# Final gated-projection output stage: column passes widened from four of 256 to two of 512, with weights loaded piecewise by a generator

A Trainium2 kernel in Tile, reviewed for correctness before it was run.

## The reference

~~~python
import jax, jax.numpy as jnp
from jax import lax
import numpy as np
D_MODEL = 1024
BATCH = 1
SEQ = 1024
DEPTH = 2
N_MIXERS = 2
N_MLA_LAYERS = (DEPTH + 1) // 2
N_GMLP_LAYERS = DEPTH // 2
MLA_HEADS = 8
QK_NOPE_DIM = 128
QK_ROPE_DIM = 64
V_HEAD_DIM = 128
Q_LORA_RANK = 384
KV_LORA_RANK = 256
ROPE_BASE = 10000.0
Q_BLOCK = 128
GMLP_CHUNK = 128
GMLP_HALF = 2 * D_MODEL
GMLP_GROUPS = 8
GMLP_GROUP_DIM = GMLP_HALF // GMLP_GROUPS
D_FF = 4 * D_MODEL
PLE_DIM = 256
NORM_EPS = 1e-6
MAX_POS_OFFSET = 4096
kernel_name = "hybrid_mla_chunked_gmlp_trunk"
def rms_norm(x, g):
    xf = x.astype(jnp.float32)
    y = xf * lax.rsqrt(jnp.mean(xf * xf, axis=-1, keepdims=True) + NORM_EPS)
    return (y * g.astype(jnp.float32)).astype(x.dtype)
def layer_norm(x, g, b):
    xf = x.astype(jnp.float32)
    mu = jnp.mean(xf, axis=-1, keepdims=True)
    xc = xf - mu
    y = xc * lax.rsqrt(jnp.mean(xc * xc, axis=-1, keepdims=True) + NORM_EPS)
    return (y * g.astype(jnp.float32) + b.astype(jnp.float32)).astype(x.dtype)
def rope_cos_sin(positions):
    inv_freq = ROPE_BASE ** (-(jnp.arange(0, QK_ROPE_DIM, 2, dtype=jnp.float32) / QK_ROPE_DIM))
    ang = positions.astype(jnp.float32)[..., None] * inv_freq
    return jnp.cos(ang), jnp.sin(ang)
def apply_rope(x, cos, sin):
    x1, x2 = jnp.split(x.astype(jnp.float32), 2, axis=-1)
    return jnp.concatenate([x1 * cos - x2 * sin, x2 * cos + x1 * sin], axis=-1).astype(x.dtype)
def mla_mixer(hn, cos, sin, w_down, q_lora_g, kv_lora_g, w_uq, w_ukv,
              q_nope_g, q_rope_g, k_nope_g, k_rope_g, w_out):
    B, S, _ = hn.shape
    H = MLA_HEADS
    lat = hn @ w_down
    c_q, c_kv, k_rope = jnp.split(lat, [Q_LORA_RANK, Q_LORA_RANK + KV_LORA_RANK], axis=-1)
    c_q = rms_norm(c_q, q_lora_g)
    c_kv = rms_norm(c_kv, kv_lora_g)
    q = (c_q @ w_uq).reshape(B, S, H, QK_NOPE_DIM + QK_ROPE_DIM)
    q_nope, q_rope = jnp.split(q, [QK_NOPE_DIM], axis=-1)
    kv = (c_kv @ w_ukv).reshape(B, S, H, QK_NOPE_DIM + V_HEAD_DIM)
    k_nope, v = jnp.split(kv, [QK_NOPE_DIM], axis=-1)
    q_nope = rms_norm(q_nope, q_nope_g)
    q_rope = apply_rope(rms_norm(q_rope, q_rope_g), cos[:, :, None], sin[:, :, None])
    k_nope = rms_norm(k_nope, k_nope_g)
    k_rope = apply_rope(rms_norm(k_rope, k_rope_g), cos, sin)
    scale = (QK_NOPE_DIM + QK_ROPE_DIM) ** -0.5
    outs = []
    for j in range(S // Q_BLOCK):
        q0 = j * Q_BLOCK
        kend = q0 + Q_BLOCK
        s = (jnp.einsum('bqhd,bkhd->bhqk', q_nope[:, q0:kend], k_nope[:, :kend])
             + jnp.einsum('bqhr,bkr->bhqk', q_rope[:, q0:kend], k_rope[:, :kend]))
        s = s.astype(jnp.float32) * scale
        causal = jnp.arange(kend)[None, :] <= (q0 + jnp.arange(Q_BLOCK))[:, None]
        s = jnp.where(causal, s, -jnp.inf)
        pr = jax.nn.softmax(s, axis=-1).astype(v.dtype)
        outs.append(jnp.einsum('bhqk,bkhd->bqhd', pr, v[:, :kend]))
    o = jnp.concatenate(outs, axis=1).reshape(B, S, H * V_HEAD_DIM)
    return o @ w_out
def gmlp_mixer(hn, w_in, ln_g, ln_b, w_s, b_s, w_out):
    B, S, _ = hn.shape
    z = jax.nn.gelu(hn @ w_in)
    u, v = jnp.split(z, 2, axis=-1)
    v = layer_norm(v, ln_g, ln_b)
    v = v.reshape(B, S // GMLP_CHUNK, GMLP_CHUNK, GMLP_GROUPS, GMLP_GROUP_DIM)
    mask = jnp.tril(jnp.ones((GMLP_CHUNK, GMLP_CHUNK), dtype=w_s.dtype))
    ws = w_s * mask
    sv = jnp.einsum('gts,bnsgd->bntgd', ws, v) + b_s.T[None, None, :, :, None]
    y = u * sv.reshape(B, S, GMLP_HALF)
    return y @ w_out
def setup_inputs(seed: int = 0) -> dict:
    key = jax.random.key(seed)
    ks = iter(jax.random.split(key, 40))
    def nrm(shape, scale):
        return jax.random.normal(next(ks), shape, dtype=jnp.float32) * scale
    def gain(shape):
        return 1.0 + nrm(shape, 0.02)
    nA, nB, D = N_MLA_LAYERS, N_GMLP_LAYERS, D_MODEL
    x = nrm((BATCH, SEQ, D), 1.0)
    p = nrm((DEPTH, BATCH, SEQ, PLE_DIM), 1.0)
    offs = jax.random.randint(next(ks), (BATCH, 1), 0, MAX_POS_OFFSET, dtype=jnp.int32)
    positions = offs + jnp.arange(SEQ, dtype=jnp.int32)[None, :]
    down_w = Q_LORA_RANK + KV_LORA_RANK + QK_ROPE_DIM
    return {
        "x": x,
        "p": p,
        "positions": positions,
        "norm_mix": gain((DEPTH, D)),
        "norm_ffn": gain((DEPTH, D)),
        "norm_ple": gain((DEPTH, D)),
        "mla_w_down": nrm((nA, D, down_w), D ** -0.5),
        "mla_q_lora_g": gain((nA, Q_LORA_RANK)),
        "mla_kv_lora_g": gain((nA, KV_LORA_RANK)),
        "mla_w_uq": nrm((nA, Q_LORA_RANK, MLA_HEADS * (QK_NOPE_DIM + QK_ROPE_DIM)), Q_LORA_RANK ** -0.5),
        "mla_w_ukv": nrm((nA, KV_LORA_RANK, MLA_HEADS * (QK_NOPE_DIM + V_HEAD_DIM)), KV_LORA_RANK ** -0.5),
        "mla_q_nope_g": gain((nA, QK_NOPE_DIM)),
        "mla_q_rope_g": gain((nA, QK_ROPE_DIM)),
        "mla_k_nope_g": gain((nA, QK_NOPE_DIM)),
        "mla_k_rope_g": gain((nA, QK_ROPE_DIM)),
        "mla_w_out": nrm((nA, MLA_HEADS * V_HEAD_DIM, D), 0.5 * (MLA_HEADS * V_HEAD_DIM) ** -0.5),
        "gmlp_w_in": nrm((nB, D, 2 * GMLP_HALF), D ** -0.5),
        "gmlp_ln_g": gain((nB, GMLP_HALF)),
        "gmlp_ln_b": nrm((nB, GMLP_HALF), 0.02),
        "gmlp_w_s": nrm((nB, GMLP_GROUPS, GMLP_CHUNK, GMLP_CHUNK), GMLP_CHUNK ** -0.5),
        "gmlp_b_s": 1.0 + nrm((nB, GMLP_GROUPS, GMLP_CHUNK), 0.1),
        "gmlp_w_out": nrm((nB, GMLP_HALF, D), 0.5 * GMLP_HALF ** -0.5),
        "ffn_w_up": nrm((DEPTH, D, D_FF), D ** -0.5),
        "ffn_w_down": nrm((DEPTH, D_FF, D), 0.5 * D_FF ** -0.5),
        "ple_w_gate": nrm((DEPTH, D, D), D ** -0.5),
        "ple_w_proj": nrm((DEPTH, PLE_DIM, D), PLE_DIM ** -0.5),
    }
def reference(x, p, positions, norm_mix, norm_ffn, norm_ple,
              mla_w_down, mla_q_lora_g, mla_kv_lora_g, mla_w_uq, mla_w_ukv,
              mla_q_nope_g, mla_q_rope_g, mla_k_nope_g, mla_k_rope_g, mla_w_out,
              gmlp_w_in, gmlp_ln_g, gmlp_ln_b, gmlp_w_s, gmlp_b_s, gmlp_w_out,
              ffn_w_up, ffn_w_down, ple_w_gate, ple_w_proj):
    cos, sin = rope_cos_sin(positions)
    h = x
    for i in range(DEPTH):
        hn = rms_norm(h, norm_mix[i])
        j = i // N_MIXERS
        if i % N_MIXERS == 0:
            mix = mla_mixer(hn, cos, sin, mla_w_down[j], mla_q_lora_g[j], mla_kv_lora_g[j],
                            mla_w_uq[j], mla_w_ukv[j], mla_q_nope_g[j], mla_q_rope_g[j],
                            mla_k_nope_g[j], mla_k_rope_g[j], mla_w_out[j])
        else:
            mix = gmlp_mixer(hn, gmlp_w_in[j], gmlp_ln_g[j], gmlp_ln_b[j],
                             gmlp_w_s[j], gmlp_b_s[j], gmlp_w_out[j])
        h = h + mix
        hn = rms_norm(h, norm_ffn[i])
        h = h + jnp.square(jax.nn.relu(hn @ ffn_w_up[i])) @ ffn_w_down[i]
        hn = rms_norm(h, norm_ple[i])
        h = h + jax.nn.sigmoid(hn @ ple_w_gate[i]) * (p[i] @ ple_w_proj[i])
    return h
_first_inputs = setup_inputs
def setup_inputs(seed=0):
    import zlib
    import numpy as np
    out = dict(_first_inputs(seed))
    spreads = {}
    factors = {'norm_mix': 8.0,
     'norm_ffn': 3.982,
     'norm_ple': 8.0,
     'mla_q_lora_g': 8.0,
     'mla_kv_lora_g': 8.0,
     'mla_q_nope_g': 8.0,
     'mla_q_rope_g': 8.0,
     'mla_k_nope_g': 8.0,
     'mla_k_rope_g': 8.0,
     'gmlp_ln_g': 8.0,
     'gmlp_ln_b': 8.0}
    for name, (base, spread) in spreads.items():
        noise = np.random.default_rng([zlib.crc32(name.encode()), seed]).standard_normal(out[name].shape)
        drawn = base * np.exp(spread * noise) if base else spread * noise
        out[name] = __import__('jax').numpy.asarray(drawn.astype(out[name].dtype))
    for name, factor in factors.items():
        out[name] = (out[name] * factor).astype(out[name].dtype)
    return out
_narrow_inputs = setup_inputs
def setup_inputs(seed=0):
    out = dict(_narrow_inputs(seed))
    wider = {'norm_ple': 12.0, 'gmlp_ln_g': 3.8, 'gmlp_ln_b': 3.84, 'gmlp_b_s': 4.32}
    for name, times in wider.items():
        mean = out[name].mean()
        out[name] = (mean + times * (out[name] - mean)).astype(out[name].dtype)
    return out
_drawn_inputs = setup_inputs
def setup_inputs(seed=0):
    import zlib
    import numpy as np
    out = dict(_drawn_inputs(seed))
    spreads = {}
    factors = {}
    for name, (base, spread) in spreads.items():
        noise = np.random.default_rng([zlib.crc32(name.encode()), seed]).standard_normal(out[name].shape)
        drawn = base * np.exp(spread * noise) if base else spread * noise
        out[name] = __import__('jax').numpy.asarray(drawn.astype(out[name].dtype))
    for name, factor in factors.items():
        out[name] = (out[name] * factor).astype(out[name].dtype)
    return out
~~~

## The kernel before

This version passed the check below.

Parts that the change does not touch are left out, as marked.

~~~python
from contextlib import ExitStack
import concourse.bass as bass
import concourse.tile as tile
from concourse import mybir
from concourse.masks import make_identity
from concourse._compat import with_exitstack
F32 = mybir.dt.float32
F32R = mybir.dt.float32r
BF16 = mybir.dt.bfloat16
I32 = mybir.dt.int32
AF = mybir.ActivationFunctionType
ALU = mybir.AluOpType
AX = mybir.AxisListType
P = 128
T = 1024
D = 1024
KT = D // P
NB = T // P
H = 8
ND = 128
RD = 64
QL = 384
KL = 256
LAT = QL + KL + RD
FF = 4096
GH = 2048
EPS = 1e-6
SCALE = (ND + RD) ** -0.5
NEG = -1e30
QB, PB = 2, 2
LEAD = 16
LNEXP = "natural_log_exp_and_others"
HALF_PI = 1.5707963267948966
TWO_PI = 6.283185307179586
@with_exitstack
def trunk(ctx: ExitStack, tc: tile.TileContext, I, out):
    nc = tc.nc
    V, S, G, PE = nc.vector, nc.scalar, nc.gpsimd, nc.tensor
    const = ctx.enter_context(tc.tile_pool(name="const", bufs=1))
    pa = ctx.enter_context(tc.tile_pool(name="pa", bufs=2))
    ph = ctx.enter_context(tc.tile_pool(name="ph", bufs=8))
    pw = ctx.enter_context(tc.tile_pool(name="pw", bufs=8))
    pr = ctx.enter_context(tc.tile_pool(name="pr", bufs=4))
    pt = ctx.enter_context(tc.tile_pool(name="pt", bufs=4))
    pb = ctx.enter_context(tc.tile_pool(name="pb", bufs=1))
    ps = ctx.enter_context(tc.tile_pool(name="ps", bufs=2, space=bass.MemoryType.PSUM))
    pd = ctx.enter_context(tc.tile_pool(name="pd", bufs=1, space=bass.MemoryType.DRAM))
    def psg(name):
        return ps.tile([P, 1024], F32, tag="g", name=name, bufs=2)
    def pso(name):
        return ps.tile([P, 512], F32, tag="o", name=name, bufs=4)
    def tmp(name, shape=None, dt=F32):
        return pt.tile(shape or [P, 1024], dt, tag="t", name=name)
# ... lines 54 to 57 left out
    idf = const.tile([P, P], F32, name="idf")
    make_identity(nc, idf)
    onesr = const.tile([P, P], F32R, name="onesr")
    epst = const.tile([P, 1], F32, name="epst")
# ... lines 62 to 65 left out
    G.memset(const.tile([P, LEAD], F32, name="lead"), 0.0)
    NG = 3 * 2 * KT + 2
    gT = const.tile([P, NG], F32, name="gT")
    gqk = const.tile([P, 1], F32, name="gqk")
    def gains_in(pool, parts, name, eng):
        nr = sum(n for _, n in parts)
        raw = pool.tile([nr, P], F32, name=f"graw{name}")
# ... lines 73 to 85 left out
    cnt = [0]
    def split(hi, lo, src):
        S.copy(hi, src)
        V.tensor_tensor(lo, src, f32(hi), op=ALU.subtract)
    def load_block(w, k0, f0, nk=4, nf=256):
        cnt[0] += 1
        i = cnt[0]
        raw = pr.tile([P, nk, nf], F32, tag="raw", name=f"raw{i}")
        nc.sync.dma_start(raw, w[k0 * P:(k0 + nk) * P, f0:f0 + nf].rearrange("(k p) f -> p k f", p=P))
        hi = pw.tile([P, nk, nf], F32R, tag="w", name=f"wh{i}")
        lo = pw.tile([P, nk, nf], F32R, tag="w", name=f"wl{i}")
        split(hi, lo, raw)
        return hi, lo
    def load_packed(w, k0, f0, nk, nf):
        cnt[0] += 1
        i = cnt[0]
        raw = pr.tile([P, nk, nf], F32, tag="raw", name=f"raw{i}")
        nc.sync.dma_start(raw, w[k0 * P:(k0 + nk) * P, f0:f0 + nf].rearrange("(k p) f -> p k f", p=P))
        both = pw.tile([P, 2, nk, nf], F32R, tag="w", name=f"wb{i}")
# ... lines 105 to 107 left out
    CS = [slice(0, 512), slice(512, T)]
# ... lines 109 to 136 left out
    class Norm:
# ... lines 138 to 146 left out
        def add_split(self, k, c, hk):
            n = f"{self.name}_{k}{c}"
            hi = phn.tile([P, 512], F32R, tag="hn", name=f"{n}h")
            lo = phn.tile([P, 512], F32R, tag="hn", name=f"{n}l")
# ... lines 151 to 153 left out
        def add_square(self, k, c, hk):
            n = f"{self.name}_{k}{c}"
            if self.acc is None:
                self.acc = pb.tile([P, T], F32, tag="acc", name=f"{self.name}_acc")
# ... lines 158 to 178 left out
        def roots(self, *chunks):
            if self.rb is None:
                self.rb = pb.tile([P, T], F32, tag="rb", name=f"{self.name}_rb")
# ... lines 182 to 197 left out
        def tokens(self, c, pp=None):
            if self.r is None:
                self.r = const.tile([P, NB], F32, tag="rtok", name=f"{self.name}_r")
# ... lines 201 to 205 left out
    class NormX(Norm):
        def __init__(self, name, gains, place):
# ... lines 208 to 210 left out
            self.hpark = pd.tile([KT, P, T], F32, name=f"{name}_hpark")
# ... lines 212 to 246 left out
        def square(self, k, h):
            if self.acc is None:
                self.acc = pb.tile([P, T], F32, tag="acc", name=f"{self.name}_acc")
# ... lines 250 to 255 left out
    def part(pool, tag, shape, name, idx):
        if name not in tiles:
            tiles[name] = pool.tile(shape, F32R, tag=tag, name=name)
        return tiles[name][:, idx]
    def single(name, c, q):
        return tuple(phn.tile([P, 512], F32R, tag="hn", name=f"{name}{c}{q}{x}") for x in "hl")
    def halved(name, c, q):
        t = part(pb, "pth" if q < 2 else "ptl", [P, 2, 2, 512], f"{name}{c}_{q // 2}", q % 2)
        return t[:, 0], t[:, 1]
    def whole(name, c, q):
        t = part(pa, "a", [P, 4, 2, 512], f"{name}{c}", q)
        return t[:, 0], t[:, 1]
# ... lines 268 to 271 left out
    def wino_weights(w, n):
# ... lines 273 to 275 left out
        for g in range(2):
            r = pr.tile([P, KT, P], F32, tag="raw", name=f"{name}r{g}")
# ... lines 278 to 281 left out
        def new(what):
# ... lines 283 to 285 left out
            return pool.tile([P, 2, 4, P], F32R, tag=tag, name=f"{name}{what}")
# ... lines 287 to 290 left out
        def sums(x):
            pool, tag = (pb, {"a": "acc", "b": "rb"}[x]) if n == 0 else (ph, "h")
            s = pool.tile([P, 2, 4, P], F32, tag=tag, name=f"{name}s{x}")
# ... lines 294 to 309 left out
    PRODUCTS = [("B21", "y"), ("B11", "x"), ("T1", "z"), ("T2", "x"), ("B22", "z"), ("T3", "x"), ("T4", "x")]
    OPENS = {0, 1, 2}
    def product_x(o, t, xs, first, qs=range(4)):
        for q in qs:
            hi, lo = xs[q]
            wh, wl = t[:, 0, q], t[:, 1, q]
            st = first and q == 0
            for l, r, x, y in ((wh, hi, st, False), (wh, lo, False, False), (wl, hi, False, q == 3)):
                PE.matmul(o, l, r, start=x, stop=y, skip_group_check=not first)
    def wino_up(w, F, nrm, first, h, nm, out, side):
        nfp = F // 256
        gens = {0: first[0], 1: wino_weights(w, 1)}
# ... lines 322 to 411 left out
    NS = FF // 512
    def ffn(i, nrm, h0, nxt, late, first, h=None):
        up, down = I["ffn_w_up"][i], I["ffn_w_down"][i]
        apark = pd.tile([FF // P, P, T], F32, name=f"f{i}_apark")
        def out(k, row):
            nc.sync.dma_start(apark[k], row)
        def slice_in(s):
            rhs = []
            if s % 2:
                ah, al = (pa.tile([P, 4, T], F32R, tag="a", name=f"f{i}_a{x}{s}") for x in "hl")
            for k in range(4):
                raw = pr.tile([P, T], F32, tag="raw", name=f"f{i}ar{s}{k}")
# ... lines 424 to 427 left out
                else:
                    row = []
                    for c in range(2):
                        hi, lo = (phn.tile([P, 512], F32R, tag="hn", name=f"f{i}a{s}{k}{c}{x}") for x in "hl")
# ... lines 432 to 444 left out
        for s in range(NS):
# ... lines 446 to 449 left out
            def step(j):
                if s == 0:
                    h.append(ph.tile([P, T], F32, tag="h", name=f"f{i}h{j}"))
# ... lines 453 to 460 left out
        return h
    def down_slice(w, k0, rhs, h, name, nxt, seq=False, before=None, after=None):
        bl = None
        for q in range(4):
# ... lines 465 to 478 left out
    def up_first(w):
        gen, ready = [], []
        def after(j):
            if j == 3:
                gen.append(wino_weights(w, 0))
            if j in (4, 5, 6):
                ready.append(next(gen[0]))
        return gen, ready, after
    def down_sweeps(w, k0, rhs, h, name, nxt, late):
        for c in range(2):
            for j in range(KT):
                bl = [load_packed(w, k0, j * P, 4, P)]
                for u, cs in gemm(bl, rhs, 0, f"{name}{j}{c}", only=c):
                    V.tensor_tensor(h[j][:, cs], u, h[j][:, cs], op=ALU.add)
                nxt.add(j, c, h[j][:, CS[c]])
                if c == 1:
                    if j == 1:
                        nxt.halve(0)
                    if j == 3:
                        nxt.sums(0, pso(f"{name}st"))
                        nxt.roots(0)
                        late()
    def p_split(i):
        pth = pb.tile([P, 2, T], F32R, tag="pth", name=f"pth{i}")
        ptl = pb.tile([P, 2, T], F32R, tag="ptl", name=f"ptl{i}")
        for hf in range(2):
            raw = pr.tile([P, 4, 256], F32, tag="raw", name=f"praw{i}{hf}")
            nc.sync.dma_start(raw, I["p"][i, 0, hf * 512:(hf + 1) * 512, :].rearrange("(b p) f -> p b f", p=P))
            for k in range(2):
                pp = pso(f"pp{i}{hf}{k}")
                for b in range(4):
                    PE.transpose(pp[:, b * P:(b + 1) * P], raw[:, b, k * P:(k + 1) * P], idf)
                split(pth[:, k, CS[hf]], ptl[:, k, CS[hf]], pp)
        return pth, ptl
    def ple(i, h, nrm, nxt, pth, ptl):
        wg, wp = I["ple_w_gate"][i], I["ple_w_proj"][i]
        sig = [pa.tile([P, 4, T], F32, tag="a", name=f"sig{i}{j}") for j in range(2)]
        def gate(j, c):
            bl = [load_block(wg, 0, j * P, nk=8, nf=P)]
            for u, cs in gemm(bl, nrm.hn, 0, f"pg{i}{j}{c}", only=c):
                if j == 0 and c == 1:
                    nrm.finish(1, psg(f"pst{i}")[:, :512])
                sg = sig[j // 4][:, j % 4, cs]
                V.tensor_tensor(sg, u, nrm.rb[:, cs], op=ALU.mult)
                S.activation(sg, sg, AF.Sigmoid)
        wj = {}
        def proj(j, c):
            if c == 0:
                wj[j] = [load_packed(wp, 0, j * P, 2, P)]
            for u, cs in gemm(wj[j], rhs, 0, f"pj{i}{j}{c}", only=c):
                sg = sig[j // 4][:, j % 4, cs]
                V.tensor_tensor(sg, u, sg, op=ALU.mult)
# ... lines 531 to 534 left out
        rhs = chunked(pth, ptl, 2)
        for j in range(KT):
            gate(j, 0)
        for j in range(KT):
            proj(j, 0)
            gate(j, 1)
            if j > 0:
                proj(j - 1, 1)
        proj(KT - 1, 1)
    def load_cols(w, f0, name, slots):
        nf = 256 if slots == "w" else 512
        if slots == "w":
            parts = [tuple(pw.tile([P, 4, 256], F32R, tag="w", name=f"{name}{x}{j}") for x in "hl") for j in range(2)]
            ks = [0, 4]
        elif slots == "a":
            dst = [pa.tile([P, 8, 512], F32R, tag="a", name=f"{name}{x}") for x in "hl"]
            parts = [(dst[0][:, 2 * j:2 * j + 2], dst[1][:, 2 * j:2 * j + 2]) for j in range(4)]
            ks = [0, 2, 4, 6]
        else:
            dst = [pb.tile([P, 4, 512], F32R, tag=f"pt{x}", name=f"{name}{x}") for x in "hl"]
            parts = [(dst[0][:, 2 * j:2 * j + 2], dst[1][:, 2 * j:2 * j + 2]) for j in range(2)]
            parts += [tuple(pw.tile([P, 2, 512], F32R, tag="w", name=f"{name}{x}{j}") for x in "hl") for j in range(2)]
            ks = [4, 6, 0, 2]
        for k0, (hi, lo) in zip(ks, parts):
            nk = hi.shape[1]
            raw = pr.tile([P, nk, nf], F32, tag="raw", name=f"{name}r{k0}")
            nc.sync.dma_start(raw, w[k0 * P:(k0 + nk) * P, f0:f0 + nf].rearrange("(k p) f -> p k f", p=P))
            split(hi, lo, raw)
            yield [(k0 + k, hi[:, k], lo[:, k]) for k in range(nk)]
    def gmlp(h, nrm, nxt, after):
        w_in, w_out = I["gmlp_w_in"][0], I["gmlp_w_out"][0]
        vpark = pd.tile([NB, P, GH], F32, name="vpark")
        vst = tmp("vst", [P, NB, 5, 6])
        def proj_mm(o, w, b):
            c, bs = b // 4, slice((b % 4) * P, (b % 4 + 1) * P)
            for x, (k, wh, wl) in enumerate(w):
                rh, rl = nrm.hn[k][c]
                mm(o, rh[:, bs], wh, x == 0, False)
                mm(o, rh[:, bs], wl, False, False)
                mm(o, rl[:, bs], wh, False, x == KT - 1)
        def spatial_weights():
            wr = pr.tile([P, 8, P], F32, tag="raw", name="wsraw")
            nc.sync.dma_start(wr, I["gmlp_w_s"][0].rearrange("g t s -> t g s"))
            G.affine_select(out=wr, in_=wr, compare_op=ALU.is_ge, fill=0.0, base=0,
                            pattern=[[0, 8], [-1, P]], channel_multiplier=1)
            wsh = pb.tile([P, 8, P], F32R, tag="acc", name="wsh")
            wsl = pb.tile([P, 8, P], F32R, tag="rb", name="wsl")
            for hf in range(2):
                pp = pso(f"wsp{hf}")
                for g in range(4):
                    PE.transpose(pp[:, g * P:(g + 1) * P], wr[:, hf * 4 + g], idf)
                gs = slice(hf * 4, hf * 4 + 4)
                split(wsh[:, gs], wsl[:, gs], pp.rearrange("p (g t) -> p g t", t=P))
            braw = tmp("braw")
            nc.sync.dma_start(braw[:8, :P], I["gmlp_b_s"][0])
            bp = pso("bsp")
            PE.transpose(bp[:, :8], braw[:8, :P], idf[:8, :8])
            bst = const.tile([P, 8], F32, name="bst")
            V.tensor_copy(bst, bp[:, :8])
# ... lines 594 to 596 left out
        def stats(cc, b, o):
            _, f0, nf = plan[cc]
            t = tmp(f"vg{cc}{b}")[:, :nf]
            last = S.activation(t, o, AF.Gelu_apprx_tanh, scale=nrm.r[:, b:b + 1])
            V.bn_stats(vst[:, b, cc], t)
            G.dma_start(vpark[b, :, f0:f0 + nf], t)
            return last
        for cc, (_, f0, nf) in enumerate(plan):
            parts = load_cols(w_in, GH + plan[cc + 1][1], f"wv{cc + 1}", plan[cc + 1][0]) if cc < 4 else load_cols(w_in, 0, "wu0", "x")
            nw = []
            o = {}
            for b in range(NB):
                if cc > 0:
                    o[b] = pso(f"vp{cc}{b}")
                elif b % 2 == 0:
                    two = pso(f"vp{cc}{b}")
                    o[b], o[b + 1] = two[:, :nf], two[:, nf:]
                proj_mm(o[b][:, :nf], w, b)
                if cc == 0 and b == 2:
                    for j in range(KT):
                        nrm.add_split(j, 1, h[j][:, CS[1]])
                    nrm.sums(0, psg("gst0")[:, :512])
                if cc == 0 and b == 3:
                    nrm.sums(1, psg("gst1")[:, :512])
                    nrm.roots(0, 1)
                    tk = psg("gtok")
                    for c in range(2):
                        nrm.tokens(c, tk[:, CS[c]])
                if cc == 0 and (b < 3 or b % 2 == 0):
                    continue
                for x in sorted(o):
                    last = stats(cc, x, o.pop(x)[:, :nf])
                if b >= 2:
                    with tc.issue_after(last.ins):
                        for _ in range(2 if cc == 0 else 1):
                            nw += next(parts, [])
            w = nw
            if cc == 2:
                wsh, wsl, bst = spatial_weights()
        r = nrm.r
        mv = const.tile([P, NB, 2], F32, name="mv")
# ... lines 638 to 640 left out
        for gp in range(4):
            f0 = gp * 512
            gb = tmp(f"gb{gp}", [P, 2, 512])
            G.dma_start(gb[:, 0], I["gmlp_ln_g"][:, f0:f0 + 512].broadcast_to([P, 512]))
            G.dma_start(gb[:, 1], I["gmlp_ln_b"][:, f0:f0 + 512].broadcast_to([P, 512]))
            if gp > 0:
                w = [t for part in load_cols(w_in, f0, f"wu{gp}", "x") for t in part]
            yh, yl = (pa.tile([P, 4, T], F32R, tag="a", name=f"y{x}{gp}") for x in "hl")
            vhl = tmp(f"vhl{gp}", [P, 2, 512], F32R)
            us, vr = {}, {}
            def prep(b):
                if b % 2 == 0:
                    vr[0] = pr.tile([P, 2, 512], F32, tag="raw", name=f"vr{gp}{b}")
                    nc.sync.dma_start(vr[0], vpark[b:b + 2, :, f0:f0 + 512].rearrange("b p f -> p b f"))
                v = vr[0][:, b % 2]
                V.tensor_scalar(v, v, mv[:, b, 0:1], rs[:, b:b + 1], op0=ALU.subtract, op1=ALU.mult)
                G.tensor_tensor(v, v, gb[:, 0], op=ALU.mult)
                G.tensor_tensor(v, v, gb[:, 1], op=ALU.add)
                split(vhl[:, 0], vhl[:, 1], v)
            def unit(b):
                o = pso(f"up{gp}{b}")
                proj_mm(o, w, b)
                if b % 2 == 0:
                    us[b] = us[b + 1] = tmp(f"u{gp}{b}", [P, 2, 512])
                S.activation(us[b][:, b % 2], o, AF.Gelu_apprx_tanh, scale=r[:, b:b + 1])
            def spatial(b):
                u = us[b][:, b % 2]
                o = pso(f"sv{gp}{b}")
                for e in range(2):
                    g = 2 * gp + e
# ... lines 671 to 678 left out
            def turn_y(b):
                u = us.pop(b)[:, b % 2]
                pp = pso(f"yp{gp}{b}")
                for j in range(4):
                    PE.transpose(pp[:, j * P:(j + 1) * P], u[:, j * P:(j + 1) * P], idf)
                bs = slice(b * P, (b + 1) * P)
                split(yh[:, :, bs], yl[:, :, bs], pp.rearrange("p (j t) -> p j t", t=P))
            for b in range(NB + 2):
                if b >= 2:
                    spatial(b - 2)
                if b < NB:
                    unit(b)
                if 1 <= b <= NB:
                    prep(b - 1)
                if b >= 2:
                    turn_y(b - 2)
            down_slice(w_out, 4 * gp, chunked(yh, yl, 4), h, f"go{gp}", nxt if gp == 3 else None, seq=True,
                       after=after if gp == 3 else None)
    def ple_out(i, h, nrm):
        wg, wp = I["ple_w_gate"][i], I["ple_w_proj"][i]
        def weights(q):
            f0 = q * 256
            both = tmp(f"ewp{q}", [P, 2, 2, 256], F32R)
            raw = pr.tile([P, 2, 256], F32, tag="raw", name=f"ewpr{q}")
            nc.sync.dma_start(raw, wp[:, f0:f0 + 256].rearrange("(k p) f -> p k f", p=P))
            split(both[:, 0], both[:, 1], raw)
            pj = [(both[:, 0, k], both[:, 1, k]) for k in range(2)]
            if q % 2:
                t = pa.tile([P, 2, 8, 256], F32R, tag="a", name=f"ewg{q}")
                parts = [(t[:, 0, 4 * j:4 * j + 4], t[:, 1, 4 * j:4 * j + 4]) for j in range(2)]
            else:
                parts = [tuple(pw.tile([P, 4, 256], F32R, tag="w", name=f"ewg{q}{j}{x}") for x in "hl") for j in range(2)]
            gt = []
            for j, (hi, lo) in enumerate(parts):
                raw = pr.tile([P, 4, 256], F32, tag="raw", name=f"ewgr{q}{j}")
                nc.sync.dma_start(raw, wg[j * 512:(j + 1) * 512, f0:f0 + 256].rearrange("(k p) f -> p k f", p=P))
                split(hi, lo, raw)
                gt += [(hi[:, k], lo[:, k]) for k in range(4)]
            return pj, gt
        nw = weights(0)
        yield
        nrm.tokens(0)
        pth, ptl = halves[i]
        for q in range(4):
            pj, gt = nw
            for b in range(NB):
                if q < 3 and b == 4:
                    nw = weights(q + 1)
                bs = slice(b * P, (b + 1) * P)
                if b % 2:
                    o, o2 = pso(f"e{q}{b}"), pso(f"eh{q}{b}")
                    oh = o2[:, :256]
                else:
                    o = psg(f"e{q}{b}")
                    oh = o[:, 512:768]
                og, op = o[:, :256], o[:, 256:512]
                for k in range(2):
                    wh, wl = pj[k]
                    mm(op, pth[:, k, bs], wh, k == 0, False)
                    mm(op, pth[:, k, bs], wl, False, False)
                    mm(op, ptl[:, k, bs], wh, False, k == 1)
                for f in range(2):
                    PE.transpose(oh[:, f * P:(f + 1) * P], h[2 * q + f][:, bs], idf)
                hs = slice((b % 4) * P, (b % 4 + 1) * P)
                for k in range(KT):
                    rh, rl = nrm.hn[k][b // 4]
                    wh, wl = gt[k]
                    mm(og, rh[:, hs], wh, k == 0, False)
                    mm(og, rh[:, hs], wl, False, False)
                    mm(og, rl[:, hs], wh, False, k == KT - 1)
                if q == 0 and b == 2:
                    nrm.finish(1, pso("est1"))
                    nrm.tokens(1)
                t = tmp(f"et{q}{b}")[:, :256]
                S.activation(t, og, AF.Sigmoid, scale=nrm.r[:, b:b + 1])
                V.tensor_tensor(t, op, t, op=ALU.mult)
                V.tensor_tensor(t, oh, t, op=ALU.add)
                nc.sync.dma_start(out[0, bs, q * 256:(q + 1) * 256], t)
    def mla(h, park):
        w_down, w_uq, w_ukv, w_out = (I[n][0] for n in ("mla_w_down", "mla_w_uq", "mla_w_ukv", "mla_w_out"))
        with tc.tile_pool(name="pm", bufs=1) as pm:
            g0 = gain(0, 0)
            idr = pm.tile([P, P], F32R, name="idr")
            V.tensor_copy(idr, idf)
            idb = pm.tile([P, P], BF16, name="idb")
            V.tensor_copy(idb, idf)
            maskf = tmp("maskf")
            G.memset(maskf[:, :P], 0.0)
            G.affine_select(out=maskf[:, :P], in_=maskf[:, :P], compare_op=ALU.is_ge, fill=NEG, base=0,
                            pattern=[[-1, P]], channel_multiplier=1)
            maskb = pm.tile([P, P], BF16, name="maskb")
            V.tensor_copy(maskb, maskf[:, :P])
            def small_loads():
                pi = pm.tile([NB, P], I32, name="posi")
                G.dma_start(pi, I["positions"].rearrange("o (b p) -> (o b) p", p=P))
                gq = pm.tile([P, 2, RD], F32, name="gq")
                G.dma_start(gq[:, 0], I["mla_q_rope_g"].broadcast_to([P, RD]))
                G.dma_start(gq[:, 1], I["mla_k_rope_g"].broadcast_to([P, RD]))
                inv = pm.tile([P, 32], F32, name="inv")
# ... lines 778 to 784 left out
            def load_x(b):
                xraw[b] = pr.tile([P, D], F32, tag="raw", name=f"x{b}")
                nc.sync.dma_start(xraw[b], I["x"][0, b * P:(b + 1) * P, :])
            gb, pi, gq, inv = small_loads()
            load_x(0)
            wraw = [pa.tile([P, 4, LAT], F32, tag="a", name=f"wdraw{j}") for j in range(2)]
            for k in range(KT):
                nc.sync.dma_start(wraw[k // 4][:, k % 4], w_down[k * P:(k + 1) * P, :])
                if k == 0:
                    load_x(1)
            wd = []
            def down_weight(k):
                if k < 4:
                    hi = ph.tile([P, LAT], F32R, tag="h", name=f"wdh{k}")
                    lo = ph.tile([P, LAT], F32R, tag="h", name=f"wdl{k}")
                elif k < 6:
                    hi = pm.tile([P, LAT], F32R, tag="pt", name=f"wdh{k}", bufs=4)
                    lo = pm.tile([P, LAT], F32R, tag="pt", name=f"wdl{k}", bufs=4)
                elif k < 7:
                    hi = pw.tile([P, LAT], F32R, tag="w", name=f"wdh{k}")
                    lo = pw.tile([P, LAT], F32R, tag="w", name=f"wdl{k}")
                else:
                    both = pm.tile([P, 2, LAT], F32R, tag="kt", name="wdk7")
                    hi, lo = both[:, 0], both[:, 1]
                raw = wraw[k // 4][:, k % 4]
                if k == 1:
# ... lines 811 to 816 left out
            glat = pb.tile([P, QL + KL], F32, tag="rb", name="glat")
# ... lines 818 to 820 left out
            c4 = [pa.tile([P, 4, T], F32R, tag="a", name=f"c4{x}") for x in "hl"]
            c1 = pb.tile([P, 2, T], F32R, tag="pth", name="c1")
            ct = [(c4[0][:, k], c4[1][:, k]) for k in range(4)] + [(c1[:, 0], c1[:, 1])]
            kr = pb.tile([P, NB, RD], F32, tag="acc", name="kr")
# ... lines 825 to 827 left out
            def block_x(b):
                x = xraw.pop(b)
                bs = slice(b * P, (b + 1) * P)
                xp = [pso(f"xp{b}{hf}") for hf in range(2)]
                for k in range(KT):
                    PE.transpose(xp[k // 4][:, (k % 4) * P:(k % 4 + 1) * P], x[:, k * P:(k + 1) * P], idf)
                xh = pm.tile([P, KT, P], F32R, tag="q", name=f"xh{b}", bufs=QB)
                xl = pm.tile([P, KT, P], F32R, tag="p", name=f"xl{b}", bufs=PB)
# ... lines 836 to 847 left out
            def square_x(b, x, xh, xl):
                bs = slice(b * P, (b + 1) * P)
                ss0 = const.tile([P, 1], F32, tag="ss0", name=f"ss0{b}", bufs=3)
                xs = tmp(f"xs{b}")
                S.activation(xs, x, AF.Square, scale=1.0 / 32.0, accum_out=ss0)
                G.tensor_tensor(xs, f32(xh).rearrange("p k t -> p (k t)"), f32(xl).rearrange("p k t -> p (k t)"), op=ALU.add)
                G.dma_start(park[:, :, bs].rearrange("k p t -> p k t"), xs.rearrange("p (k t) -> p k t", t=P))
                ss0s[b] = ss0
            def block_lat(b):
                xh, xl = xhl.pop(b)
                lp = psg(f"lat{b}")
                A, B = lp[:, :QL], lp[:, 512:512 + KL + RD]
                for k in range(KT):
                    if k == len(wd):
                        down_weight(k)
                    wh, wl = wd[k]
                    st, en = k == 0, k == KT - 1
                    mm(A, xh[:, k], wh[:, :QL], st, False)
                    mm(B, xh[:, k], wh[:, QL:], st, False)
# ... lines 867 to 869 left out
                    mm(B, xl[:, k], wh[:, QL:], False, en)
                    if k == 6 and b in late_x:
                        square_x(b, *late_x[b])
                    if k == KT - 1 and b == 0:
                        rotary()
                    yield
                ss = const.tile([P, 4], F32, tag="ssl", name=f"ssl{b}", bufs=2)
                lat = tmp(f"lats{b}")
                for j, (c0, n) in enumerate(((0, QL), (512, KL), (512 + KL, RD))):
                    S.activation(lat[:, :n], lp[:, c0:c0 + n], AF.Square, scale=n ** -0.5, accum_out=ss[:, j:j + 1])
                v0 = const.tile([P, 1], F32, tag="v0", name=f"v0{b}", bufs=2)
# ... lines 881 to 887 left out
            def block_c(b):
                bs = slice(b * P, (b + 1) * P)
                lat = lats.pop(b)
                cp, cq = pso(f"cp{b}"), pso(f"cq{b}")
                for k in range(4):
                    PE.transpose(cp[:, k * P:(k + 1) * P], lat[:, k * P:(k + 1) * P], idf)
                PE.transpose(cq[:, :P], lat[:, 4 * P:5 * P], idf)
                cpv = cp.rearrange("p (k t) -> p k t", t=P)
                S.copy(c4[0][:, :, bs], cpv)
                V.tensor_tensor(c4[1][:, :, bs], cpv, f32(c4[0][:, :, bs]), op=ALU.subtract)
                S.copy(c1[:, 0, bs], cq[:, :P])
                V.tensor_tensor(c1[:, 1, bs], cq[:, :P], f32(c1[:, 0, bs]), op=ALU.subtract)
            def drain(*gens):
                live = list(gens)
                n = 0
                while live:
                    for j, g in list(enumerate(gens)):
                        if g in live and n >= 3 * j and next(g, True):
                            live.remove(g)
                    n += 1
            krt = pb.tile([P, T], F32R, tag="rb", name="krt")
            def rotary_key(hf):
                hb = slice(hf * 4, hf * 4 + 4)
                kd = tmp(f"kd{hf}")
                kt1 = kd[:, :256].rearrange("p (b d) -> p b d", d=RD)
                kt2 = kd[:, 256:512].rearrange("p (b d) -> p b d", d=RD)
                khl = tmp(f"khl{hf}", [P, 4, 2, RD], F32R)
                V.tensor_tensor(kt1, kr[:, hb], tab[:, 2, hb], op=ALU.mult)
                V.tensor_tensor(kt2[:, :, :32], kr[:, hb, 32:], tab[:, 3, hb, :32], op=ALU.mult)
# ... lines 917 to 921 left out
            def turn_key(hf, khl):
                kp = pso(f"krp{hf}").bitcast(F32R)
                for b in range(4):
                    PE.transpose(kp[:, b * P:(b + 1) * P], khl[:, b].rearrange("p a d -> p (a d)"), idr)
                S.copy(krt[:, CS[hf]], f32(kp))
            kT, vt, qt, prob, O, proj, pts = ({} for _ in range(7))
            qb = pm.tile([P, NB, ND + RD], F32, tag="qb", name="qb")
# ... lines 929 to 932 left out
            def q_weights(hp, part):
                n = 384
                nk = 2 - part
                raw = pr.tile([P, nk, n], F32, tag="raw", name=f"qw{hp}{part}")
                nc.sync.dma_start(raw, w_uq[part * 256:part * 256 + nk * P, hp * n:(hp + 1) * n].rearrange("(k p) f -> p k f", p=P))
                if part == 0:
                    hi, lo = (pw.tile([P, 2, n], F32R, tag="w", name=f"qw{x}{hp}") for x in "hl")
# ... lines 940 to 942 left out
                else:
                    both = pw.tile([P, 2, n], F32R, tag="w", name=f"qw2{hp}")
                    head_split(both[:, 0], both[:, 1], raw[:, 0])
                    wq[hp].append((both[:, 0], both[:, 1]))
            def kv_weights(hd):
                raw = pr.tile([P, 2, 256], F32, tag="raw", name=f"kvw{hd}")
                nc.sync.dma_start(raw, w_ukv[:, hd * 256:(hd + 1) * 256].rearrange("(k p) f -> p k f", p=P))
                both = pw.tile([P, 2, 2, 256], F32R, tag="w", name=f"kvb{hd}")
                head_split(both[:, 0], both[:, 1], raw)
                wkv[hd] = [(both[:, 0, k], both[:, 1, k]) for k in range(2)]
            def product(o, bs, w, k0):
                for k, (wh, wl) in enumerate(w):
                    ch, cl = ct[k0 + k]
                    mm(o, ch[:, bs], wh, k == 0, False)
                    mm(o, ch[:, bs], wl, False, False)
                    mm(o, cl[:, bs], wh, False, k == len(w) - 1)
            def project(hd, p):
                if p == 0:
                    kT[hd] = pm.tile([P, 2, T], F32R, tag="kt", name=f"kT{hd}")
                u = f"{hd}{p}"
                bss = [slice((2 * p + i) * P, (2 * p + i + 1) * P) for i in range(2)]
                pk = pso(f"pk{u}")
                kv = pk.rearrange("p (i d) -> p i d", i=2)
                for i in range(2):
                    product(kv[:, i], bss[i], wkv[hd], 3)
                t = tmp(f"tq{u}")
                kn = t[:, :256].rearrange("p (i d) -> p i d", i=2)
                qa = t[:, 256:640].rearrange("p (i d) -> p i d", i=2)
                dup = t[:, 640:896].rearrange("p (i e d) -> p i e d", i=2, e=2)
                tb = t[:, 896:].rearrange("p (i d) -> p i d", i=2)
                vv = pm.tile([P, 2, 256], F32R, tag="v", name=f"v{u}", bufs=8)
# ... lines 974 to 978 left out
                if hd % 2 == 0:
                    for i in range(2):
                        pq = pso(f"pq{u}{i}")[:, :384]
                        product(pq, bss[i], wq[hd // 2], 0)
                        S.copy(qa[:, i], pq[:, :192])
# ... lines 984 to 988 left out
                ss = const.tile([P, 6], F32, tag="ssq", name=f"ssq{u}", bufs=3)
# ... lines 990 to 1008 left out
            tab = pb.tile([P, 4, NB, RD], F32, tag="ptl", name="tab")
# ... lines 1010 to 1021 left out
            pos = const.tile([P, NB], F32, name="pos")
# ... lines 1023 to 1042 left out
            def turn(hd, p):
# ... lines 1044 to 1056 left out
                q = pm.tile([P, 2, 2, 256], F32R, tag="q", name=f"q{u}", bufs=QB)
# ... lines 1058 to 1061 left out
            def prob_tile(name):
                np_[0] += 1
                if np_[0] % 3 == 0:
                    return pb.tile([P, T], F32, tag="acc", name=name)
                return pm.tile([P, T], F32, tag="p", name=name, bufs=PB)
            def scores(hd, p, rows):
                q = qt[hd, p]
                kh, kl = kT[hd][:, 0], kT[hd][:, 1]
                for i in rows:
# ... lines 1071 to 1088 left out
                    sm = const.tile([P, 4], F32, tag="sm", name=f"sm{u}", bufs=4)
# ... lines 1090 to 1096 left out
            def turn_p(hd, p, groups):
                pp = [prob[hd, 2 * p + i] for i in range(2)]
                res = pts.setdefault((hd, p), [])
                for g in groups:
# ... lines 1101 to 1111 left out
                    pt_ = pm.tile([P, 2, 512], F32R, tag="pt", name=f"pt{hd}{p}{g}", bufs=4)
# ... lines 1113 to 1115 left out
            def values(hd, p):
# ... lines 1117 to 1132 left out
                if p == 0:
                    O[hd] = ph.tile([P, T], F32, tag="h", name=f"O{hd}")
# ... lines 1135 to 1138 left out
            for x in range(1, nu + 3):
# ... lines 1140 to 1161 left out
                if x == nu:
                    oh, ol = (pa.tile([P, 4, T], F32R, tag="a", name=f"o4{x}") for x in "hl")
# ... lines 1164 to 1167 left out
                    for k in range(KT):
                        t = ph.tile([P, T], F32, tag="h", name=f"h{k}")
# ... lines 1170 to 1175 left out
    def rope_tables(tab, pos, gq, inv):
        MAGIC = 12582912.0
# ... lines 1178 to 1187 left out
        hp = const.tile([P, 1], F32, name="hp")
# ... lines 1189 to 1205 left out
    def rsqrt_small(ss, eps, name):
        n = ss.shape[1]
        v, r, t = (const.tile([P, 8], F32, tag=f"rs{x}", name=f"{name}{x}", bufs=3)[:, :n] for x in "vrt")
# ... lines 1209 to 1215 left out
    park = pd.tile([KT, P, T], F32, name="park")
# ... lines 1217 to 1228 left out
    phn = ctx.enter_context(tc.tile_pool(name="phn", bufs=32))
    n1 = NormX("n1", gain(1, 0), place0)
    rhs1 = []
    for k in range(4, 8):
        pair = []
        for c in range(2):
            oh = phn.tile([P, 512], F32R, tag="hn", name=f"oh{k}{c}")
            ol = phn.tile([P, 512], F32R, tag="hn", name=f"ol{k}{c}")
# ... lines 1237 to 1253 left out
_INS = ["x", "p", "positions", "norm_mix", "norm_ffn", "norm_ple", "mla_w_down", "mla_q_lora_g", "mla_kv_lora_g",
# ... lines 1255 to 1257 left out
_OUTS = [((1, 1024, 1024), "float32")]
def kernel(**inputs):
# ... lines 1260 to 1266 left out
    for name in _INS:
        a = _np.ascontiguousarray(inputs[name])
        arrays[f"in_{name}_dram"] = a
        args[name] = nc.dram_tensor(f"in_{name}_dram", a.shape, _mybir.dt.from_np(a.dtype), kind="ExternalInput").ap()
    outs = []
    for i, (shape, dtype) in enumerate(_OUTS):
        dt = _mybir.dt.from_np(_np.dtype(dtype))
        outs.append(nc.dram_tensor(f"out_{i}_dram", shape, dt, kind="ExternalOutput").ap())
# ... lines 1275 to 1279 left out
~~~

## The change

The last stage, `ple_out`, should sweep the tokens twice with 512-column outputs instead of four times with 256-column outputs, so each matmul fills a PSUM bank and fewer instructions are issued. Weights come from a generator, `weights(q)`, that yields after the projection weights and after each pair of gate k-tiles. The first half is mostly prefetched before the stage's own `yield`. The second half is loaded one piece per token block from block 3 onward, so its DMA and splitting overlap the first half's matmuls.

~~~diff
--- before.py
+++ after.py
@@ -695,51 +695,51 @@
             down_slice(w_out, 4 * gp, chunked(yh, yl, 4), h, f"go{gp}", nxt if gp == 3 else None, seq=True,
                        after=after if gp == 3 else None)
     def ple_out(i, h, nrm):
         wg, wp = I["ple_w_gate"][i], I["ple_w_proj"][i]
+        def load(dst, w, k0, nk, f0, name):
+            hi, lo = dst
+            raw = pr.tile([P, nk, 512], F32, tag="raw", name=f"{name}r")
+            nc.sync.dma_start(raw, w[k0 * P:(k0 + nk) * P, f0:f0 + 512].rearrange("(k p) f -> p k f", p=P))
+            split(hi, lo, raw)
+            return [(hi[:, k], lo[:, k]) for k in range(nk)]
         def weights(q):
-            f0 = q * 256
-            both = tmp(f"ewp{q}", [P, 2, 2, 256], F32R)
-            raw = pr.tile([P, 2, 256], F32, tag="raw", name=f"ewpr{q}")
-            nc.sync.dma_start(raw, wp[:, f0:f0 + 256].rearrange("(k p) f -> p k f", p=P))
-            split(both[:, 0], both[:, 1], raw)
-            pj = [(both[:, 0, k], both[:, 1, k]) for k in range(2)]
-            if q % 2:
-                t = pa.tile([P, 2, 8, 256], F32R, tag="a", name=f"ewg{q}")
-                parts = [(t[:, 0, 4 * j:4 * j + 4], t[:, 1, 4 * j:4 * j + 4]) for j in range(2)]
-            else:
-                parts = [tuple(pw.tile([P, 4, 256], F32R, tag="w", name=f"ewg{q}{j}{x}") for x in "hl") for j in range(2)]
-            gt = []
-            for j, (hi, lo) in enumerate(parts):
-                raw = pr.tile([P, 4, 256], F32, tag="raw", name=f"ewgr{q}{j}")
-                nc.sync.dma_start(raw, wg[j * 512:(j + 1) * 512, f0:f0 + 256].rearrange("(k p) f -> p k f", p=P))
-                split(hi, lo, raw)
-                gt += [(hi[:, k], lo[:, k]) for k in range(4)]
-            return pj, gt
-        nw = weights(0)
+            pj, gt = [], []
+            both = [tmp(f"ewp{q}{x}", [P, 2, 512], F32R) for x in "hl"]
+            pj += load(both, wp, 0, 2, q * 512, f"ewp{q}")
+            yield pj, gt
+            if q:
+                whole = [pa.tile([P, KT, 512], F32R, tag="a", name=f"ewg{q}{x}") for x in "hl"]
+            for k0 in range(0, KT, 2):
+                if q:
+                    dst = [t[:, k0:k0 + 2] for t in whole]
+                else:
+                    dst = [pw.tile([P, 2, 512], F32R, tag="w", name=f"ewg{q}{k0}{x}") for x in "hl"]
+                gt += load(dst, wg, k0, 2, q * 512, f"ewg{q}{k0}")
+                yield pj, gt
+        first = weights(0)
+        for _ in range(4):
+            pj, gt = next(first)
         yield
+        next(first)
         nrm.tokens(0)
         pth, ptl = halves[i]
-        for q in range(4):
-            pj, gt = nw
+        for q in range(2):
+            if q == 0:
+                more = weights(1)
             for b in range(NB):
-                if q < 3 and b == 4:
-                    nw = weights(q + 1)
+                if q == 0 and b >= 3:
+                    nw = next(more)
                 bs = slice(b * P, (b + 1) * P)
-                if b % 2:
-                    o, o2 = pso(f"e{q}{b}"), pso(f"eh{q}{b}")
-                    oh = o2[:, :256]
-                else:
-                    o = psg(f"e{q}{b}")
-                    oh = o[:, 512:768]
-                og, op = o[:, :256], o[:, 256:512]
+                o, oh = psg(f"e{q}{b}"), pso(f"eh{q}{b}")
+                og, op = o[:, :512], o[:, 512:]
                 for k in range(2):
                     wh, wl = pj[k]
                     mm(op, pth[:, k, bs], wh, k == 0, False)
                     mm(op, pth[:, k, bs], wl, False, False)
                     mm(op, ptl[:, k, bs], wh, False, k == 1)
-                for f in range(2):
-                    PE.transpose(oh[:, f * P:(f + 1) * P], h[2 * q + f][:, bs], idf)
+                for f in range(4):
+                    PE.transpose(oh[:, f * P:(f + 1) * P], h[4 * q + f][:, bs], idf)
                 hs = slice((b % 4) * P, (b % 4 + 1) * P)
                 for k in range(KT):
                     rh, rl = nrm.hn[k][b // 4]
                     wh, wl = gt[k]
@@ -748,13 +748,15 @@
                     mm(og, rl[:, hs], wh, False, k == KT - 1)
                 if q == 0 and b == 2:
                     nrm.finish(1, pso("est1"))
                     nrm.tokens(1)
-                t = tmp(f"et{q}{b}")[:, :256]
+                t = tmp(f"et{q}{b}")[:, :512]
                 S.activation(t, og, AF.Sigmoid, scale=nrm.r[:, b:b + 1])
                 V.tensor_tensor(t, op, t, op=ALU.mult)
                 V.tensor_tensor(t, oh, t, op=ALU.add)
-                nc.sync.dma_start(out[0, bs, q * 256:(q + 1) * 256], t)
+                nc.sync.dma_start(out[0, bs, q * 512:(q + 1) * 512], t)
+            if q == 0:
+                pj, gt = nw
     def mla(h, park):
         w_down, w_uq, w_ukv, w_out = (I[n][0] for n in ("mla_w_down", "mla_w_uq", "mla_w_ukv", "mla_w_out"))
         with tc.tile_pool(name="pm", bufs=1) as pm:
             g0 = gain(0, 0)
~~~

## The check

The check is the build for the chip, then a run in the instruction-level simulator with its race detector on. The run must end, and the outputs must be finite and agree with the reference within bounds. The ways it can end:

A. it passes
B. a data race: two accesses to the same memory (SBUF, PSUM or DRAM) that nothing orders, a PSUM bank conflict among them
C. a semaphore race: a wait that different increments can meet, or an increment or clear that is not ordered with a wait and can change what the wait sees
D. deadlock or hang: instructions wait on each other for ever, whether the build finds the cycle, the simulator stops, or the run times out
E. NaN or inf turns up in an output or on the way
F. wrong values: finite, but they differ from the reference by more than the check allows
G. a read of memory that was never written or still holds another tile's data, or an access out of bounds
H. the build refuses the kernel: no space, an operand or instruction that the hardware rules do not allow, or a check of the builder such as low-precision accumulation
I. the chip stops the program with an error

## The review, before the run

**Generator counts.** `weights(q)` yields once after `pj` and once per `k0` in 0, 2, 4, 6, which makes five. For q = 0, four `next(first)` calls come before the stage's `yield` and one after, so `gt` has eight entries before use. `pj` and `gt` are lists extended in place, so the earlier unpacking stays valid. For q = 1, `b >= 3` gives five calls, at b = 3 to 7. `StopIteration` cannot occur, and `pj, gt = nw` gets the full lists.

**Shapes and indices.** Weight slices, the `h[4 * q + f]` transposes and the output columns `q * 512` agree. `both` is [P, 2, 512] F32R, 4 KiB per partition, equal to the `t` slot size. Local `whole` hides the outer function only inside `weights`, and q = 0 never reads it.

**PSUM.** `psg` is two banks: `og = o[:, :512]` and `op = o[:, 512:]` each own one, so neither group's start clears the other's written-bits (the Trainium skill, "PSUM — Partial Sum Buffer"). `oh` has its own `pso` bank. Two `g` slots and four `o` slots fill eight banks. Each vector instruction reads one PSUM tensor.

**Tag `w`.** The first half uses 4 × 2 = 8 tiles of 4 KiB, all eight slots. Six are taken before the `yield`, leaving two for whatever runs there. The last pair follows the `yield`. This is tight but plausible.

**Tag `a`.** The second half takes both 16 KiB slots, which the earlier stage should have finished with.

**Tag `raw`.** Each staging tile dies after its split, so four slots suffice.

**Tag `t`: the least trusted place.** `pt` has `bufs=4`, and `tmp` always uses tag `t`. The old code kept hi and lo of the projection weights in one tile, so the current and next sets held two slots and left two for `et`. The new line `both = [tmp(f"ewp{q}{x}", [P, 2, 512], F32R) for x in "hl"]` takes two slots per set.

Trip by trip:
- Before the loop, `ewp0h` and `ewp0l` hold two slots. Both are read in every block of q = 0, so they are freed only after the `op` matmuls of b = 7.
- Blocks 0 to 2 rotate `et00`, `et01` and `et02` through the other two slots.
- At b = 3, `nw = next(more)` runs before the block's compute. Its first step writes `ewp1h` and `ewp1l`, which take those two slots. They are read until q = 1, b = 7.
- `et03` is then first written by `S.activation(t, og, AF.Sigmoid, ...)`. All four slots are held by `ewp0h`, `ewp0l`, `ewp1h` and `ewp1l`, so it waits.

The earliest release is `ewp0h` or `ewp0l`, after the matmuls of b = 7. Those matmuls write `psg("e07")`, and tag `g` has two slots. `e05` needs `e03` released, and `e07` needs `e05` released. `e03` is read by the sigmoid into `et03` and by the following multiply, which are the instructions that wait. The cycle is `et03` → `ewp0` release → matmuls of b = 7 → `e07` → `e05` → `e03` release → `et03`.

Reordering does not break the cycle. First writes of one tag keep code order, so `et03` cannot go ahead of `ewp1h` and `ewp1l`. Nor can PE run ahead past two `g` slots. The scheduler should find no slot and report the deadlock at build time.

**Races and numerics.** Tile orders the conflicting accesses to these tiles. The three-term hi/lo products are unchanged, so values would match if the stage could run.

Chances: A 4%, B 0.5%, C 0.5%, D 92%, E 0.5%, F 1%, G 0.5%, H 1%, I 0%.

Forecast: D.

## The result

The version deadlocked.

~~~text
DeadlockException: Deadlock detected!
Tile et03_20491 (needed by I-20492, InstActivation from kernel.py::753) is waiting for a slot of tag 't' of pool 'pt' (bufs=4); all of that tag's slots are held by ewp0h_20165, ewp0l_20166, ewp1h_20449, ewp1l_20450.
Tile e05_20547 (needed by I-20549, InstMatmult from kernel.py::55) is waiting for a slot of tag 'g' of pool 'ps' (bufs=2); all of that tag's slots are held by e03_20455, e04_20502.
Tile eh07_20638 (needed by I-20645, InstMatmult from kernel.py::741) is waiting for a slot of tag 'o' of pool 'ps' (bufs=4); all of that tag's slots are held by eh03_20456, eh04_20503, eh05_20548, eh06_20593.
If the tiles on a line above must be live at the same time, raise bufs= for their tag or give some of them another tag.
  line 1277, in kernel: with _tile.TileContext(nc) as tc:
~~~

## The repair

A later version passed the same check. Against the failing version:

~~~diff
--- before.py
+++ after.py
@@ -698,19 +698,22 @@
         wg, wp = I["ple_w_gate"][i], I["ple_w_proj"][i]
         def load(dst, w, k0, nk, f0, name):
             hi, lo = dst
             raw = pr.tile([P, nk, 512], F32, tag="raw", name=f"{name}r")
             nc.sync.dma_start(raw, w[k0 * P:(k0 + nk) * P, f0:f0 + 512].rearrange("(k p) f -> p k f", p=P))
             split(hi, lo, raw)
             return [(hi[:, k], lo[:, k]) for k in range(nk)]
         def weights(q):
             pj, gt = [], []
-            both = [tmp(f"ewp{q}{x}", [P, 2, 512], F32R) for x in "hl"]
+            if q:
+                both = [pb.tile([P, 2, 512], F32R, tag=t, name=f"ewp{q}{t}") for t in ("acc", "rb")]
+            else:
+                both = [tmp(f"ewp{q}{x}", [P, 2, 512], F32R) for x in "hl"]
             pj += load(both, wp, 0, 2, q * 512, f"ewp{q}")
             yield pj, gt
             if q:
                 whole = [pa.tile([P, KT, 512], F32R, tag="a", name=f"ewg{q}{x}") for x in "hl"]
             for k0 in range(0, KT, 2):
                 if q:
                     dst = [t[:, k0:k0 + 2] for t in whole]
                 else:
                     dst = [pw.tile([P, 2, 512], F32R, tag="w", name=f"ewg{q}{k0}{x}") for x in "hl"]
~~~

## Why

**The lines.** Pool `pt` has `bufs=4`, and every `tmp` tile carries tag `t`. The fault is `both = [tmp(f"ewp{q}{x}", [P, 2, 512], F32R) for x in "hl"]`, run for the second half while the first half still needs its own pair. Earlier, hi and lo shared one tile, `tmp(f"ewp{q}", [P, 2, 2, 256], F32R)`. Current and next sets then took two slots and left two for the results `et`. After the change they take four and leave none.

**Code order.** Tile names carry `q` and `b`, so the trips can be read off them.

1. `ewp0h` and `ewp0l` are written before the block loop. They are read by the `op` matmuls of every block of `q == 0`, the last at b = 7.
2. `et00`, `et01` and `et02` rotate through the other two slots.
3. At b = 3, `nw = next(more)` stands above the block's own work. It first writes `ewp1h` and `ewp1l`, whose last reads come at b = 7 of `q == 1`.
4. In the same trip `S.activation(t, og, AF.Sigmoid, ...)` first writes `et03`. It comes after all four holders were written, and each holder has a reader that comes later still.

So `et03` waits for a holder to be released, and the first possible release is `ewp0h` or `ewp0l` after the b = 7 matmuls. This is the first line of the message.

**Why the tensor engine cannot run ahead to b = 7.** Those matmuls write into `e07`, and tag `g` has two slots, held by `e03` and `e04`. `e05` comes before `e07` in first-write order and needs one of them back. `e03` is read by the sigmoid into `et03` and by the multiply after it, and both are stuck. `e04` is read in the same way for `et04`, which comes after `et03` in first-write order. This is the second line of the message, and it closes the cycle.

The third line is a further effect. `V.tensor_tensor(t, oh, t, op=ALU.add)` for b = 3 needs `et03`, so `eh03` stays live. The transposes read only `h` and `idf`, so the scheduler ran them ahead until `eh03` to `eh06` filled tag `o` and `eh07` had to wait.

**The repair.** For `q == 1` it takes the pair from pool `pb`, tags `acc` and `rb`: `pb.tile([P, 2, 512], F32R, tag=t, ...)`. Tag `t` then holds `ewp0h` and `ewp0l` through the first half, with two slots left for `et`. `et03` gets a slot, `e03` and `eh03` drain, and the matmuls reach b = 7. This is a cure, because the long-lived pair has left the tag.

The new slots fit by size: `acc` and `rb` hold `[P, T]` float32 elsewhere, which is also 4 KiB per partition. They are free in time because `nrm.finish(1, ...)` and `nrm.tokens(1)` stand at b = 2, one trip before the first `next(more)`, and of the norm's statistics the sigmoid afterwards reads only `nrm.r`. The bodies of those two methods are left out, so their use of `acc` and `rb` is inferred. The passing run supports it.

The `else` branch keeps the old `tmp` pair for `q == 0` and changes nothing. In the repaired version the wider outputs, the `a` and `w` tiles and the generator's five yields are the same as in the failing one.

**Not settled.** The message offers two remedies, raising `bufs=` or giving some tiles another tag, and the repair took the second. By the count above, a fifth slot in `pt` would let `et` rotate through one. That is not run, and whether SBUF has room is not shown.

## On a chip

The build stops, so no program reaches a chip. If instructions with the same waits were emitted, the engines would wait on each other and the kernel would hang. This rests on the cycle in the code and on the Trainium skill ("Debugging Trainium Hangs"), which lists an unsatisfiable set of waits among the causes of kernel hangs.

## The review in hindsight

The review was right, and its `t` line matches the tool's first line name for name. The deciding step was counting the slots of tag `t` by lifetime: "Before the loop, `ewp0h` and `ewp0l` hold two slots", then two more at b = 3, and so "All four slots are held". It then did the necessary second half. It asked whether the matmuls that would free `ewp0` could run ahead, and showed through `g` that they cannot: "`e05` needs `e03` released". Without that step the full tag would only have meant a wait.

It did not follow tag `o`, so the `eh07` line was not foreseen. That line is an effect and the cycle closes without it.

Tag `w` was counted to all eight slots but left at "tight but plausible", because what runs at the stage's `yield` was not traced. Tag `a` was left at "should have finished with", without tracing the earlier stage. Neither tag appears in the message, and the repaired version, which keeps both, passed.

## What to carry to other kernels

When a tile is split in two or made wider, recount its tag: current set plus prefetched set plus working tiles must fit in `bufs=`, unless the instruction that frees a slot can run without the waiter, with each tile counted until its last read or write. If the tag comes out full, find the instruction that frees a slot and ask whether it can run without the waiter. A two-slot PSUM tag between them can turn the wait into a cycle, as `g` did here. Prefetched operands that live through a whole pass are better placed in a tag whose earlier tile is finished, as the repair did, than in the tag that the pass's temporaries rotate through.
